# A change to a kernel

A Trainium2 kernel in Tile. Each change is traced through the code before it is run; then its result is given, and at the end why.

## The inputs

From the reference program:

~~~python
D_MODEL = 1024
BATCH = 1
SEQ = 512
DEPTH = 2
CHUNK = 64
N_A_LAYERS = DEPTH // 2
N_B_LAYERS = DEPTH - N_A_LAYERS
HEAD_DIM = 64
N_MIX_HEADS = (3 * D_MODEL // 4) // HEAD_DIM
D_MIX = N_MIX_HEADS * HEAD_DIM
N_MEM_HEADS = 4
D_MEMQ = D_MODEL - D_MIX
N_MEM = 256
LORA_W = 64
LORA_A = 64
LORA_V = 32
LORA_G = 128
LN_X_EPS = 64e-5
RMS_EPS = 1e-6
LEFT_CHUNKS = 8
BAND = (LEFT_CHUNKS + 1) * CHUNK
PAD_LEN = LEFT_CHUNKS * CHUNK
REL_CLIP = 256
REL_TABLE = CHUNK + REL_CLIP
D_FF = 256 * ((8 * D_MODEL // 3 + 255) // 256)
CONV_W = 3
kernel_name = 'hybrid_rwkv7_chunkattn_yoco_mem'
~~~

## The kernel

This version passes the check below. Parts that the changes do not touch are left out, as marked.

~~~python
import math
from contextlib import ExitStack
import numpy as np
import concourse.bass as bass
import concourse.tile as tile
from concourse import mybir
from concourse._compat import with_exitstack
F32 = mybir.dt.float32
F32R = mybir.dt.float32r
AF = mybir.ActivationFunctionType
ALU = mybir.AluOpType
AX = mybir.AxisListType
I32 = mybir.dt.int32
PSUM = bass.MemoryType.PSUM
P = 128
S = 512
KD = 8
NPAIR = 6
NFF = 22
NMEM = 256
NCH = 8
RMS_EPS = 1e-6
LN_X_EPS = 64e-5
_VEC = [
# ... lines 25 to 33 left out
VOFF = {}
# ... lines 35 to 38 left out
NVEC = _o
_CST = [("ident", 128), ("ones_d", 2), ("blk1", 128), ("blkc", 128), ("hs1", 2), ("hsm", 2),
        ("m1", 128), ("i64", 64), ("x0", 128)]
COFF = {}
# ... lines 43 to 46 left out
NCST = _o
# ... lines 48 to 50 left out
    def put(name, a):
        o, n = COFF[name]
        c[:, o:o + n] = a
    i = np.arange(P)
    same = (i[:, None] // 64) == (i[None, :] // 64)
# ... lines 56 to 69 left out
def weave(gens, tc=None):
    live = [[g[0], float(g[1]), 0.0, 0.0, g[2] if len(g) > 2 else 0, None] for g in gens]
    now = 0.0
    while live:
        free = [e for e in live if e[5] is None or e[5]()]
        ready = [e for e in free if e[3] <= now]
        if not ready:
            now = min(e[3] for e in free)
            continue
        e = min(ready, key=lambda x: x[2] / x[1])
        e[5] = None
        try:
# ... lines 82 to 86 left out
        if callable(y):
            e[5] = y
            continue
        cost, wait = y if isinstance(y, tuple) else (y, 0)
        now += cost
        e[2] += cost
        e[3] = now + wait
@with_exitstack
def trunk_kernel(ctx, tc, A, out):
    nc = tc.nc
    PE, V, SC, GP = nc.tensor, nc.vector, nc.scalar, nc.gpsimd
    cp = ctx.enter_context(tc.tile_pool(name="cp", bufs=1))
    wp = ctx.enter_context(tc.tile_pool(name="wp", bufs=3))
    dp = ctx.enter_context(tc.tile_pool(name="dp", bufs=1, space=bass.MemoryType.DRAM))
    banks = {}
    def open_banks(stack, **n):
        for k, b in n.items():
            banks[k] = stack.enter_context(tc.tile_pool(name="ps" + k, bufs=b, space=PSUM))
    open_banks(ctx, D=2)
    cst = cp.tile([P, NCST], F32, name="cst")
    vec = cp.tile([P, NVEC], F32, name="vec")
    r1h = cp.tile([P, KD, S], F32R, name="r1h", tag="r1h")
    r1l = cp.tile([P, KD, S], F32R, name="r1l", tag="r1l")
    acc = cp.tile([P, S], F32, name="acc")
    rho = cp.tile([P, S], F32, name="rho")
    rc = cp.tile([P, 4], F32, name="rc")
    def C(name, lo=0, n=None):
        o, w = COFF[name]
        return cst[:, o + lo:o + lo + (w if n is None else n)]
    def Vc(name, i):
        return vec[:, VOFF[name][0] + i:VOFF[name][0] + i + 1]
    def ps_d(shape=(P, S)):
        return banks["D"].tile(list(shape), F32, name="psd", tag="psd")
    def ps_s(shape=(P, S)):
        return banks["S"].tile(list(shape), F32, name="pss", tag="pss")
    def ps_l(shape=(P, S)):
        return banks["L"].tile(list(shape), F32, name="psl", tag="psl")
    def ps_f():
        return banks["F"].tile([P, S], F32, name="psf", tag="psf")
    def ups():
        return ps_s((P, 8, 64))
    def open_tmp(stack, n):
        banks["tmp"] = stack.enter_context(tc.tile_pool(name="ep", bufs=n))
    def tmp(dt=F32, shape=(P, S)):
        return banks["tmp"].tile(list(shape), dt, name="tmp", tag="tmp")
    lo_on = [0]
    def split_w(raw, n, src=None):
        hi = wp.tile([P, 1024], F32R, name="whi", tag="whi")
        lo = wp.tile([P, 1024], F32R, name="wlo", tag="wlo")
        SC.copy(hi[:, :n], raw)
        if src is not None:
            SC.activation(lo[:, :n], raw, AF.Copy, scale=-1.0)
            GP.dma_start(lo[:, :n], src, accum_op=ALU.add)
        else:
            V.tensor_tensor(lo[:, :n], raw, hi[:, :n], op=ALU.subtract)
        return hi, lo
    def load_w(src, n=1024, lo=None):
        raw = wp.tile([P, 1024], F32, name="wraw", tag="wraw", bufs=2)
        nc.sync.dma_start(raw[:, :n], src)
        return split_w(raw[:, :n], n, src if (lo_on[0] if lo is None else lo) else None)
    def mm3(ps, wh, wl, ah, al, start, stop):
        PE.matmul(ps, wh, ah, start=start, stop=False)
        PE.matmul(ps, wh, al, start=False, stop=False)
        PE.matmul(ps, wl, ah, start=False, stop=stop)
    K8 = list(range(8))
    dense_at = [None]
    def behind_dense():
        return tc.issue_after(dense_at[0].ins)
    def dense(ps, units, act, order=None, start=True, stop=True):
        ks = [(w, j, k) for w, kk in units for j, k in enumerate(kk)]
        if order is not None:
            ks = [next(q for q in ks if q[2] == k) for k in order]
        for n, ((wh, wl), j, k) in enumerate(ks):
            ah, al = act(k)
            PE.matmul(ps, wh[:, j * P:(j + 1) * P], ah, start=start and n == 0, stop=False)
            dense_at[0] = PE.matmul(ps, wh[:, j * P:(j + 1) * P], al, start=False, stop=False)
            yield 432
        for n, ((wh, wl), j, k) in enumerate(ks):
            dense_at[0] = PE.matmul(ps, wl[:, j * P:(j + 1) * P], act(k)[0], start=False,
                                    stop=stop and n == len(ks) - 1)
            if n % 2 or n == len(ks) - 1:
                yield 432 if n % 2 else 216
    def run(g):
        for y in g:
            assert not callable(y) or y()
    def pair_of(h_, l_):
        return lambda k: (h_[:, k], l_[:, k])
    def split_to(h_, l_, src):
        SC.copy(h_, src)
        V.tensor_tensor(l_, src, h_, op=ALU.subtract)
    def rsqrt_small(pool, a, n):
        r = pool.tile([P, 8], F32, name="rsq", tag="rsq")
        q = pool.tile([P, 8], F32, name="rsq2", tag="rsq2")
        V.tensor_scalar(r[:, :n].bitcast(I32), a.bitcast(I32), -0.5, 1597463007.0, op0=ALU.mult, op1=ALU.add)
        for _ in range(3):
            V.tensor_tensor(q[:, :n], r[:, :n], r[:, :n], op=ALU.mult)
            V.scalar_tensor_tensor(q[:, :n], q[:, :n], -0.5, a, op0=ALU.mult, op1=ALU.mult)
            V.scalar_tensor_tensor(r[:, :n], q[:, :n], 1.5, r[:, :n], op0=ALU.add, op1=ALU.mult)
        return r
    def norm_tile(src, m, gain, h_, l_):
        sq = acc if m == 0 else tmp()
        SC.activation(sq[:], src, AF.Square)
        if m:
            V.tensor_tensor(acc[:], acc[:], sq[:], op=ALU.add)
        if gain is not None:
            scaled_split(src, m, gain, h_, l_)
    def scaled_split(src, m, gain, h_, l_):
        return (SC.activation(h_[:, m], src, AF.Copy, scale=Vc(gain, m)),
                V.scalar_tensor_tensor(l_[:, m], src, Vc(gain, m), h_[:, m], op0=ALU.mult, op1=ALU.subtract))
    norm_at = [None]
    def norm_steps(acc_, rho_, n=4, rc_=None, tied=False):
        if tied:
            yield 0, 3000
        ps = ps_s()
# ... lines 201 to 203 left out
        a = cp.tile([P, 8], F32, name="rha", tag="rha")
# ... lines 205 to 209 left out
        bc = tmp()
        norm_at[0] = V.tensor_copy(bc[:, :n * P].rearrange("p (t c) -> p t c", c=P), r[:, :n].unsqueeze(2).to_broadcast([P, n, P]))
        pt = ps_s()
        for t in range(n):
# ... lines 214 to 216 left out
    def norm_rho(*args):
        run(norm_steps(*args))
    def mem_attention(l, score, cost, dst, pr_tile, pt_tile):
        prs, pts = {}, {}
        def rows(f, hh):
            st = cp.tile([P, 16], F32, name="mst", tag="mst", bufs=2)
# ... lines 223 to 239 left out
        def turn(f, hh):
            for kt in range(2):
                ps = ps_s()
                for qt in range(4):
                    o = (qt % 2) * 256 + kt * P
                    PE.transpose(ps[:, qt * P:(qt + 1) * P], prs[f, hh, qt // 2][:, o:o + P], C("ident"))
                yield 430
                t_ = pts[f, hh, kt] = pt_tile(f, hh, kt)
                SC.copy(t_, ps[:])
        def values(f):
            pso = ps_s()
            for kt in range(2):
                for hh in range(2):
                    hs = slice(hh * 64, hh * 64 + 64)
                    PE.matmul(pso[hs, :], vm[l][:, kt, (f * 2 + hh) * 64:(f * 2 + hh + 1) * 64], pts[f, hh, kt],
                              start=kt == 0, stop=kt == 1)
            yield 1720
            dst(f, pso)
        for f in range(2):
            for hh in range(2):
                yield from rows(f, hh)
                n = f * 2 + hh
                if n > 0:
                    yield from turn((n - 1) // 2, (n - 1) % 2)
                if n == 2:
                    yield from values(0)
        yield from turn(1, 1)
        yield from values(1)
    def mem_cost(score):
        return 2 * (2 * (2 * score + 2 * 430) + 1720)
    def out_ahead(l, act, order, n, pre):
        for m in range(n):
            w = load_w(A["w_out"][l, m])
            ps = ps_d()
            pre.append((w, ps))
            yield from dense(ps[:], [(w, K8)], act, order=order, stop=False)
    def out_proj(l, act, gain, h_, l_, xT, order, pre=(), done=()):
        for m in range(KD):
            if m < len(pre):
                w, ps = pre[m]
                run(dense(ps[:], [(w, K8)], act, order=[k for k in order if k not in done], start=False))
            else:
                w = load_w(A["w_out"][l, m])
                ps = ps_f() if m in (2, 3) else ps_d()
                run(dense(ps[:], [(w, K8)], act, order=order))
            V.tensor_tensor(xT[:, m], xT[:, m], ps[:], op=ALU.add)
            norm_tile(xT[:, m], m, gain, h_, l_)
    PLAIN_RAW, BY_SEVEN = 6, (6, 7, 8, 10, 11, 12, 14, 15, 16, 18, 19)
    T1, T3, T2, T4 = range(4)
    def normed(k4, l, hp, xT, Nh, Nl, Mh, Ml):
        x2 = [tmp() for _ in range(2)]
        for u in range(2):
            k = k4 + 4 * u
            V.scalar_tensor_tensor(x2[u][:], xT[:, k], Vc(f"ln2_{l}", k), rho[:], op0=ALU.mult, op1=ALU.mult)
            split_to(Nh[:, k], Nl[:, k], x2[u][:])
        q = lambda i: x2[i // 2][:, i % 2 * 256:i % 2 * 256 + 256]
        su = hp.tile([P, 7, S], F32, name="raw", tag="raw", bufs=2)[:].rearrange("p a s -> p (a s)")[:, 0:1024]
        s_ = [su[:, i * 256:(i + 1) * 256] for i in range(4)]
        V.tensor_tensor(s_[T1], q(1), q(0), op=ALU.subtract)
        V.tensor_tensor(s_[T3], q(1), q(3), op=ALU.subtract)
        V.tensor_tensor(s_[T2], q(3), s_[T1], op=ALU.subtract)
        V.tensor_tensor(s_[T4], q(2), s_[T2], op=ALU.subtract)
        split_to(*(t[:, 2 * k4:2 * k4 + 2].rearrange("p a s -> p (a s)") for t in (Mh, Ml)), su)
    def ffn(l, hp, U, M, N, new_u, xT, after, last=None):
        (Uh, Ul), (Mh, Ml), (Nh, Nl) = U, M, N
        sp = hp.tile([P, 7, S], F32, name="sp", tag="sp")
        hid32 = {j: sp[:, j] for j in range(6)}
        def conv(g, j):
            c = tmp()
            SC.activation(c[:], g, AF.Identity, scale=Vc(f"cw2_{l}", j), bias=Vc(f"cb_{l}", j))
            conv_rest(c, g, j)
            return c
        def conv_rest(c, g, j):
            V.scalar_tensor_tensor(c[:, 1:S], g[:, 0:S - 1], Vc(f"cw1_{l}", j), c[:, 1:S], op0=ALU.mult, op1=ALU.add)
            V.scalar_tensor_tensor(c[:, 2:S], g[:, 0:S - 2], Vc(f"cw0_{l}", j), c[:, 2:S], op0=ALU.mult, op1=ALU.add)
            SC.activation(c[:], c[:], AF.Gelu)
        def plain(j, act, normed_):
            wg = load_w(A["ffn_in"][l, j, 0])
            wv = load_w(A["ffn_in"][l, j, 1])
            pg = ps_f()
            run(dense(pg[:], [(wg, K8)], act))
            pv = ps_f()
            run(dense(pv[:], [(wv, K8)], act))
            if normed_:
                c = conv(pg[:], j)
                V.tensor_tensor(hid32[j], pv[:], c[:], op=ALU.mult)
                return
            g = tmp()
            V.tensor_tensor(g[:], pg[:], rho[:], op=ALU.mult)
            c = conv(g[:], j)
            v = tmp()
            V.tensor_tensor(v[:], pv[:], rho[:], op=ALU.mult)
            V.tensor_tensor(hid32[j], v[:], c[:], op=ALU.mult)
        XN = lambda k0, h: [tuple(t[:, k0 + k, h * 256:h * 256 + 256] for t in (Nh, Nl)) for k in range(4)]
        XT = lambda i: [tuple(t[:, 2 * k + i // 2, i % 2 * 256:i % 2 * 256 + 256] for t in (Mh, Ml)) for k in range(4)]
        def prod(ps, w, x):
            (wh, wl), o = w
            for k in range(4):
                for n in range(2):
                    PE.matmul(ps, wh[:, o + k * P:o + k * P + P], x[k][n], start=k == n == 0, stop=False)
            for k in range(4):
                PE.matmul(ps, wl[:, o + k * P:o + k * P + P], x[k][0], start=False, stop=k == 3)
        def seven(j):
            raw = hp.tile([P, 7, S], F32, name="raw", tag="raw", bufs=2)
            g_, v_ = A["ffn_in"][l, j, 0], A["ffn_in"][l, j, 1]
            G1, S2, V2, G2, S3, S1, V1 = range(7)
            S4 = V1
            for o, src in ((V1, v_[:, 0:S]), (G1, g_[:, 0:S]), (V2, v_[:, S:2 * S]), (G2, g_[:, S:2 * S])):
                nc.sync.dma_start(raw[:, o], src)
            V.tensor_tensor(raw[:, S3:S1 + 1], raw[:, G1:V2 + 1:2], raw[:, V1:V1 + 1].to_broadcast([P, 2, S]), op=ALU.add)
            V.tensor_tensor(raw[:, S2], raw[:, S1], raw[:, G1], op=ALU.add)
            two = lambda o: split_w(raw[:, o:o + 2].rearrange("p a s -> p (a s)"), 1024)
            w_g1s2, w_s3s1, w_v2g2 = two(G1), two(S3), two(V2)
            V.tensor_tensor(raw[:, S4], raw[:, S2], raw[:, G2], op=ALU.add)
            w_s4 = split_w(raw[:, S4], S)
            h1, h2 = slice(0, 256), slice(256, 512)
            f1, f2, f3, f4 = (ps_f() for _ in range(4))
            g, c, v = tmp(), tmp(), tmp()
            prod(f1[:, h1], (w_g1s2, 0), XN(0, 0))
            SC.copy(g[:, h1], f1[:, h1])
            prod(f2[:, h1], (w_g1s2, S), XT(T2))
            V.tensor_tensor(g[:, h2], g[:, h1], f2[:, h1], op=ALU.subtract)
            prod(f1[:, h2], (w_s3s1, 0), XT(T3))
            V.tensor_tensor(c[:, h1], f1[:, h2], g[:, h2], op=ALU.subtract)
            prod(f3[:, h2], (w_s3s1, S), XT(T1))
            prod(f3[:, h1], (w_v2g2, 0), XT(T4))
            V.tensor_tensor(g[:, h2], g[:, h2], f3[:, h2], op=ALU.subtract)
            V.tensor_tensor(v[:].rearrange("p (a s) -> p a s", a=2), c[:, h1].unsqueeze(1).to_broadcast([P, 2, 256]),
                            f3[:].rearrange("p (a s) -> p a s", a=2), op=ALU.add)
            prod(f4[:, h1], (w_v2g2, S), XN(4, 0))
            prod(f4[:, h2], (w_s4, 0), XN(4, 1))
            V.tensor_tensor(g[:], g[:], f4[:], op=ALU.add)
            SC.activation(c[:], g[:], AF.Identity, scale=Vc(f"cw2_{l}", j), bias=Vc(f"cb_{l}", j))
            conv_rest(c, g[:], j)
            V.tensor_tensor(hid32[j], v[:], c[:], op=ALU.mult)
        hid = {}
        def halves(j, h, lo):
            hid[j] = h, lo
            split_to(h, lo, hid32[j])
        for j in range(PLAIN_RAW):
            plain(j, pair_of(Uh, Ul), False)
            if j < 4:
                normed(j, l, hp, xT, Nh, Nl, Mh, Ml)
        u32 = [new_u(i, F32) for i in range(2)]
        for j in range(6, NFF):
            hid32[j] = u32[(j - 6) // 8][:, (j - 6) % 8]
        for j in range(PLAIN_RAW, NFF):
            if j in BY_SEVEN:
                seven(j)
            else:
                plain(j, pair_of(Nh, Nl), True)
            if j == NFF - 2:
                hl = [hp.tile([P, 7, S], F32R, name="hl", tag="raw", bufs=2) for _ in range(2)]
                for k in range(8, 15):
                    halves(k, hl[0][:, k - 8], hl[1][:, k - 8])
        for k in range(8):
            halves(k, Mh[:, k], Ml[:, k])
        uh = new_u(0, F32R)
        sl = hp.tile([P, 7, S], F32R, name="sl", tag="sp")
        for k in range(15, NFF):
            halves(k, uh[:, k - 15], sl[:, k - 15])
        for m in range(KD):
            us = []
            for lo, n in ((8, 7), (0, 8), (15, 7)):
                us.append((load_w(A["ffn_out"][l, m][:, lo * P:(lo + n) * P], n * P), list(range(lo, lo + n))))
            if m == KD - 1 and last is not None:
                last(us, lambda k: hid[k])
                break
            ps = ps_d()
            run(dense(ps[:], us, lambda k: hid[k]))
            V.tensor_tensor(xT[:, m], xT[:, m], ps[:], op=ALU.add)
            after(m)
    top, bot = slice(0, 64), slice(64, 128)
    HS = (top, bot)
    actx = ExitStack()
    open_banks(actx, S=4, L=2)
    open_tmp(actx, 6)
    lp = actx.enter_context(tc.tile_pool(name="lp", bufs=1))
    kmT0 = lp.tile([P, 2, NMEM], F32, name="kmT0")
    vm0 = lp.tile([P, 2, 256], F32, name="vm0")
    vm = {0: vm0}
    kv1 = dp.tile([2, P, 2, 256], F32, name="kv1", tag="kv1")
    gsh = lp.tile([P, S], F32R, name="gsh")
    gsl = lp.tile([P, S], F32R, name="gsl")
    zw = lp.tile([P, S], F32R, name="zw")
    E = lp.tile([P, NCH, 65], F32, name="E")
    Tt3 = lp.tile([P, 3, NCH, 64], F32, name="Tt3")
    Tts = [Tt3[:, n_] for n_ in range(3)]
    om = lp.tile([P, 18], F32, name="om")
    blk1 = lp.tile([P, P], F32R, name="blk1")
    zs = lp.tile([P, S], F32R, name="zs")
    kneg = lp.tile([P, 6], F32, name="kneg")
    oka, kah = (lp.tile([P, 6], F32, name=n_) for n_ in ("oka", "kah"))
    aw0h = lp.tile([P, 12], F32, name="aw0h")
    Xs = [lp.tile([P, 8, 16], F32, name="Xs" + "ab"[n_]) for n_ in range(2)]
    kp = actx.enter_context(tc.tile_pool(name="kp", bufs=1))
    def kt_(name, shape=(P, S), bufs=None, dt=F32):
        if bufs is None:
            return kp.tile(list(shape), dt, name=name, tag=name)
        return kp.tile(list(shape), dt, name=name, tag=name, bufs=bufs)
    def flat(t, n):
        return t[:].rearrange("p a b c -> p (a b c)").rearrange("p (m s) -> p m s", m=n)
    def bc8(ap):
        return ap.unsqueeze(1).to_broadcast([P, 8, 64])
    def lora_load(idx):
        raw = wp.tile([P, 1024], F32, name="wraw", tag="wraw", bufs=2)
        nc.sync.dma_start(raw[:], A["lora"][idx])
        return raw
    nc.sync.dma_start(vec[:, 0:24], A["vec"][:, 0:24])
    xs = [Tt3[:, 0:2].rearrange("p m c t -> p m (c t)"),
          kt_("MQ", (P, 8, 128))[:].rearrange("p a b -> p (a b)").rearrange("p (m s) -> p m s", m=2)]
    xs += [flat(kt_("AR", (P, NCH, 2, 64), bufs=2), 2) for _ in range(2)]
    lraw = wp.tile([P, 1024], F32, name="wraw", tag="wraw", bufs=2)
    for m in range(KD):
        nc.sync.dma_start(xs[m // 2][:, m % 2], A["xT"][:, m])
        if m in (0, 2):
            u = slice(m * 256, m * 256 + 512)
            nc.sync.dma_start(lraw[:, u], A["lora"][0][:, u])
    nc.sync.dma_start(vec[:, 24:], A["vec"][:, 24:])
    kraw = wp.tile([P, 1024], F32, name="wraw", tag="wraw", bufs=2)
    nc.sync.dma_start(kraw[:], A["wA"][1])
    nc.sync.dma_start(cst, A["cst"])
    zeros = tmp()
    GP.memset(zeros[:, 0:256], 0.0)
    idle = ps_d()
    for _ in range(6):
        PE.matmul(idle[:, 0:256], zeros[:, 0:P], zeros[:, 0:256], start=True, stop=True)
    GP.memset(acc[:, 0:1], 0.0)
    SC.activation(acc[:, 0:1], acc[:, 0:1], AF.Tanh)
    GP.memset(E[:, :, 0:1], 1.0)
    hact = pair_of(r1h, r1l)
    mh, ml = (flat(kt_("ML", (P, 2, NCH, 192), bufs=2), 12)[:, 0:8].bitcast(F32R) for _ in range(2))
    macc = kt_("W", (P, 8, 64))[:].rearrange("p c t -> p (c t)")
    mrc = lp.tile([P, 4], F32, name="mrc")
    def lora_split(idx, raw, parts=1):
        hi, lo = zip(*((wp.tile([P, 1024], F32R, name="whi", tag="whi"), wp.tile([P, 1024], F32R, name="wlo", tag="wlo"))
                       for _ in range(2)))
        mraw = flat(kt_("KB", (P, NCH, 3, 64), bufs=2), 1)[:, 0, 0:1024]
        r3 = raw[:].rearrange("p (k f) -> p k f", k=8)
        m3 = mraw.rearrange("p (k f) -> p k f", k=8)
        n = 8 // parts
        for k in range(0, 8, n):
            s = slice(k * P, (k + n) * P)
            SC.copy(hi[0][:, s], raw[:, s])
            yield
            for nm, f0, f1 in ([("mux_w", 0, 64), ("mux_a", 64, 128)] if idx == 0 else [("mux_g", 0, 128)]):
                o = VOFF[nm][0] + k
                V.tensor_tensor(m3[:, k:k + n, f0:f1], r3[:, k:k + n, f0:f1],
                                vec[:, o:o + n].unsqueeze(2).to_broadcast([P, n, f1 - f0]), op=ALU.mult)
            SC.copy(hi[1][:, s], mraw[:, s])
            yield
        V.tensor_tensor(lo[0][:], raw[:], hi[0][:], op=ALU.subtract)
        V.tensor_tensor(lo[1][:], mraw, hi[1][:], op=ALU.subtract)
        yield list(zip(hi, lo))
    ls = lora_split(0, lraw, 2)
    for m in range(KD):
# ... lines 496 to 498 left out
    with tc.issue_after(last_x[0].ins), tc.issue_after(last_x[1].ins):
        lw = next(ls)
        kw = split_w(kraw[:], 1024)
        for m in range(KD):
            sq = acc if m == 0 else tmp()
# ... lines 504 to 518 left out
    for t_ in Tts:
        for h in range(2):
            GP.memset(t_[h * 64 + 32:h * 64 + 64, :, 0:32], 0.0)
    def lora_pair(idx, w, wm):
        pa, pb = ps_l(), ps_l()
        two = dense(pa[:], [(w, K8)], hact), dense(pb[:], [(wm, K8)], hact)
        for n in (0, 0, 1, 1) + (0, 1) * 6 + (0,) * 4 + (1,) * 4 if idx == 0 else (0,) * 12 + (1,) * 12:
            yield next(two[n])
        b_ = tmp()
        V.tensor_tensor(b_[:], pb[:], rho[:], op=ALU.mult)
        z = tmp()
        V.tensor_tensor(z[:], pa[:], rho[:], op=ALU.mult)
        V.tensor_tensor(z[:], z[:], b_[:], op=ALU.subtract)
        V.tensor_tensor(z[:, 1:S], z[:, 1:S], b_[:, 0:S - 1], op=ALU.add)
        if idx == 0:
            SC.activation(z[0:64, :], z[0:64, :], AF.Tanh)
            SC.copy(zw[0:64, :], z[0:64, :])
            SC.copy(zs[64:128, :], z[64:128, :])
            V.tensor_tensor(zw[64:128, :], z[0:64, :], zw[0:64, :], op=ALU.subtract)
            V.tensor_tensor(zs[0:64, :], z[64:128, :], zs[64:128, :], op=ALU.subtract)
        else:
            SC.activation(z[:], z[:], AF.Tanh, scale=0.5)
            V.tensor_scalar(z[:], z[:], 0.5, 0.5, op0=ALU.mult, op1=ALU.add)
            split_to(gsh[:], gsl[:], z[:])
    def mem_kv():
        for l in range(2):
# ... lines 545 to 551 left out
            for u in range(2):
                wh, wl = load_w(A["w_memv"][l, u])
                for j in range(4):
                    k = u * 4 + j
                    for t in range(2):
                        ws = slice(j * 256, (j + 1) * 256)
                        ts = slice(t * P, (t + 1) * P)
                        pt = ps[t][:, :256]
                        PE.matmul(pt, mh[:, k, ts], wh[:, ws], start=k == 0, stop=False)
                        PE.matmul(pt, ml[:, k, ts], wh[:, ws], start=False, stop=False)
                        PE.matmul(pt, mh[:, k, ts], wl[:, ws], start=False, stop=k == 7)
                    yield 650
            for t in range(2):
                SC.activation(vm_[:, t], ps[t][:, :256], AF.Copy, scale=mrc[:, t:t + 1])
            if l:
                nc.sync.dma_start(kv1[0], km)
                nc.sync.dma_start(kv1[1], vm_)
    MEMKV_COST = 2 * (16 * 648 + 8 * 650) + 600
    def c3(ap):
        return ap.rearrange("p (c t) -> p c t", c=NCH)
    I64 = COFF["i64"][0]
    def head_rsqrt(sq, sel, fix, bank, tied=False):
        ps = bank()
# ... lines 575 to 581 left out
        bc = tmp()
        V.tensor_copy(bc[:].rearrange("p (g c) -> p g c", c=64), r[:].unsqueeze(2).to_broadcast([P, 8, 64]))
        pt = bank()
        for t in range(4):
            PE.transpose(pt[:, t * P:(t + 1) * P], bc[:, t * P:(t + 1) * P], C("ident"))
        yield pt
    U = [(c, h, HS[h], HS[1 - h]) for c in range(NCH) for h in range(2)]
    MC = 16 * 80
    d2s = [dp.tile([2, 8, 2, 4, NCH, 32], F32, name="d2" + "ab"[n_], tag="d2" + "ab"[n_]) for n_ in range(2)]
    def prepare(i, T):
        weight = lambda j: load_w(A["wA"][i * 3 + j], lo=i > 1 or (i == 1 and j == 2))
        if i:
            T["w"] = weight(1)
        wa = kt_("wa", (P, 2, P))
        for h in range(2):
            nc.sync.dma_start(wa[HS[h]], A["wa2"][i].rearrange("p (a f) -> p a f", a=2))
        wah = kt_("wah", (P, 2, P), dt=F32R)
        wal = kt_("wal", (P, 2, P), dt=F32R)
# ... lines 600 to 607 left out
        sig = tmp()
        SC.activation(sig[:], pz[:], AF.Tanh, scale=0.5, bias=aw0h[:, 6 + i:7 + i])
        V.tensor_scalar(sig[:], sig[:], 0.5, 0.5, op0=ALU.mult, op1=ALU.add)
        th = kt_("a")
        SC.activation(th[:], pa[:], AF.Tanh, scale=0.5, bias=aw0h[:, i:i + 1])
        def proj(j, nm, nxt):
            w = T.pop("w")
            if nxt is not None:
                T["w"] = weight(nxt)
            ps = ps_d()
            yield from dense(ps[:], [(w, K8)], hact)
            p_ = tmp()
            V.tensor_tensor(p_[:], ps[:], rho[:], op=ALU.mult)
            d = kt_("v", bufs=2) if nm == "v" else kt_("krv", bufs=2)
            SC.activation(d[:], p_[:], AF.Copy, scale=om[:, j * 6 + i:j * 6 + i + 1])
            V.scalar_tensor_tensor(d[:, 1:S], p_[:, 0:S - 1], Vc("mu_" + nm, i), d[:, 1:S], op0=ALU.mult, op1=ALU.add)
            T[nm] = d
        dE = kt_("dE", (P, NCH), bufs=3)
        Ei = kt_("Ei")
        KB = kt_("KB", (P, NCH, 3, 64), bufs=2)
        AR = kt_("AR", (P, NCH, 2, 64), bufs=2)
# ... lines 629 to 632 left out
        def decay():
            cum = tmp()
            V.tensor_tensor_scan(cum[:], acc[:], sig[:], 0.0, op0=ALU.mult, op1=ALU.add)
            SC.activation(E[:, :, 1:65], c3(cum[:]), AF.Exp, scale=-math.exp(-0.5))
            SC.copy(dE[:], E[:, :, 64])
            SC.activation(Ei[:], cum[:], AF.Exp, scale=math.exp(-0.5))
            yield 0
        def keys():
            k = T["k"]
            SC.activation(kn[:], k[:], AF.Copy, scale=kneg[:, i:i + 1])
            sq = tmp()
            SC.activation(sq[:], kn[:], AF.Square)
            hr = head_rsqrt(sq, "hs1", lambda o, p: V.tensor_scalar(o, p, 1e-24, None, op0=ALU.max), ps_s, i < NPAIR - 1)
            yield next(hr)
            pr_ = next(hr)
# ... lines 648 to 652 left out
            f = tmp()
            SC.activation(f[:], th[:], AF.Identity, scale=kah[:, i:i + 1], bias=oka[:, i:i + 1])
            V.tensor_tensor(kh[:], k[:], f[:], op=ALU.mult)
            T["keys"] = V.tensor_tensor(KB[:, :, 0, :], c3(kh[:]), c3(Ei[:]), op=ALU.mult)
# ... lines 657 to 661 left out
            d1 = dp.tile([2, 4, NCH, 16, 16], F32, name="d1", tag="d1", bufs=2)
            for u in range(4):
                rw = slice(u * 32, u * 32 + 32)
                SC.copy(Lc[rw], psl[rw, :, u % 2 * 32:u % 2 * 32 + 32])
                for b_ in range(2):
                    o = u * 32 + b_ * 16
                    nc.sync.dma_start(d1[b_, u].rearrange("c i s -> i c s"), Lc[o:o + 16, :, b_ * 16:b_ * 16 + 16])
            T["scores"] = pe, SC.copy(KB[:, :, 2, :], KB[:, :, 0, :])
            Lr = kt_("Lr", (P, 16, 16))
            for g in range(2):
                for b_ in range(2):
                    o = g * 64 + b_ * 32
                    nc.sync.dma_start(Lr[o:o + 32], d1[b_].rearrange("u c i s -> (u c) i s"))
            X, X0 = Xs[i % 2], C("x0").rearrange("p (m i) -> p m i", i=16)
            for q in range(15):
                k, n = q // 2 + 1, 15 - q
                L1 = Lr[:, q + 1:, q:q + 1]
                if q == 0:
                    u = kt_("Xu", (P, 120))
                    uv = u[:].rearrange("p (m i) -> p m i", i=15)
                    V.tensor_tensor(uv, L1.rearrange("p i o -> p o i").to_broadcast([P, 8, 15]),
                                    X0[:, :, 0:1].to_broadcast([P, 8, 15]), op=ALU.mult)
                    V.tensor_tensor(X[:, :, 1:], X0[:, :, 1:], uv, op=ALU.add)
                    continue
# ... lines 686 to 691 left out
                uv = u[:, 0:k * n].rearrange("p (m i) -> p m i", i=n)
                V.tensor_tensor(uv, L1.rearrange("p i o -> p o i").to_broadcast([P, k, n]),
                                X[:, 0:k, q:q + 1].to_broadcast([P, k, n]), op=ALU.mult)
                V.tensor_tensor(X[:, 0:k, q + 1:], X[:, 0:k, q + 1:], uv, op=ALU.add)
            d2 = d2s[i % 2]
            for g in range(2):
                for b_ in range(2):
                    o = g * 64 + b_ * 32
                    nc.sync.dma_start(d2[b_, :, g, :, :, b_ * 16:b_ * 16 + 16].rearrange("m u c i -> (u c) m i"),
                                      X[o:o + 32])
            Tc = kt_("Tc", (P, NCH, 32))
            for u in range(4):
                T["sent"] = nc.sync.dma_start(Tc[u * 32:u * 32 + 32], d2[:, :, :, u].rearrange("b m g c i -> (b m g) c i"))
            T.update(Lc=Lc, Tc=Tc)
            yield MC
# ... lines 707 to 721 left out
        at = {1: decay(), n0: kk, n0 + 3: kk, n0 + 6: kk, n0 + 8: bo}
# ... lines 723 to 732 left out
    PREP_COST = 24 * 648 + 860 + 700 + 430 + MC + 430
    def front(i, T, nxt=None):
        v, KB, AR, Tt, Lc, Tc = c3(T["v"][:]), T["KB"], T["AR"], T["Tt"], T["Lc"], T["Tc"]
        ML = kt_("ML", (P, 2, NCH, 192), bufs=2)
        for c4 in range(2):
# ... lines 738 to 743 left out
            for h in range(2):
                V.tensor_tensor(ML[:, h, c4 * 4:c4 * 4 + 4, 0:128], ps[h][:],
                                C("m1").unsqueeze(1).to_broadcast([P, 4, 128]), op=ALU.mult)
            yield 1000
        Rq = kt_("Rq", (P, 8, 64), bufs=2)
        SC.copy(Rq[:], AR[:, :, 1, :])
        VT = kt_("VT", (P, 3, NCH, 64), bufs=2)
        def rows_kb():
            ps = [ups(), ups()]
            for c in range(8):
                for h in range(2):
                    PE.transpose(ps[h][:, c], KB[HS[h], c, 1 - h:3 - h].rearrange("p s t -> p (s t)"),
                                 cst[HS[h], I64:I64 + 64])
            for h in range(2):
                SC.copy(ML[:, h, :, 128:192], ps[h][:])
        def rows_av():
            ps = [ups(), ups()]
            for c in range(8):
                for h in range(2):
                    PE.matmul(ps[h][HS[h], c], AR[HS[h], c, 0], cst[HS[h], I64:I64 + 64], start=True, stop=True)
                for h in range(2):
                    PE.matmul(ps[h][HS[1 - h], c], v[HS[h], c], C("blkc", h * 64, 64)[HS[h]], start=True, stop=True)
            for h in range(2):
                SC.copy(VT[:, h], ps[h][:])
# ... lines 768 to 771 left out
        if nxt is not None:
            yield lambda: "scores" in nxt
        else:
            yield 0, 9000
        def tied():
            order = ExitStack()
            for ins in (dense_at[0],) if nxt is None else (nxt["keys"], *nxt["scores"]):
                order.enter_context(tc.issue_after(ins.ins))
            return order
# ... lines 781 to 785 left out
        ps = ps_s((P, 8, 16))
# ... lines 787 to 795 left out
        Y = kt_("Y", (P, NCH, 16))
        with tied():
            SC.copy(Y[:], ps[:])
            for u in range(4):
                rw = slice(u * 32, u * 32 + 32)
                tt = SC.copy(Tt[rw, :, u % 2 * 32:u % 2 * 32 + 32], Tc[rw])
                if nxt is None and u == 0:
                    tc.keep_in_program_order(tt)
        yield 200, 600
        ps = ps_s((P, 8, 16))
# ... lines 806 to 816 left out
    FRONT_COST = 2 * 1000 + 1000 + 3 * 800
    def own_tiles():
        return (kt_("W", (P, 8, 64)), kt_("MQ", (P, 8, 128)), kt_("X", (P, 8, 32)), kt_("Tl", (P, NCH, 32)),
                kt_("g2h", (P, P), dt=F32R), kt_("g2l", (P, P), dt=F32R), ps_l)
    def other_tiles():
        ar = kt_("AR", (P, NCH, 2, 64), bufs=2)[:].rearrange("p c s t -> p (c s t)")
        part = lambda o, n: ar[:, o:o + 8 * n].rearrange("p (c t) -> p c t", c=8)
        mq = kt_("KB", (P, NCH, 3, 64), bufs=2)[:].rearrange("p c s t -> p (c s t)")[:, 0:1024]
        mq = mq.rearrange("p (c t) -> p c t", c=8)
        g = kt_("Lr", (P, 2, P), dt=F32R)
        return part(0, 64), mq, part(512, 32), part(768, 32), g[:, 0], g[:, 1], ps_d
    def back(i, T, dst, tiles=own_tiles, go=None):
        Rq, dE, bon, ML, VT, Tt = (T[n] for n in ("Rq", "dE", "bon", "ML", "VT", "Tt"))
        W, MQ, X5, Tl, g2h, g2l, bank = tiles()
        for lo in (slice(0, 32), slice(64, 96)):
            V.transpose(Tl[lo], Tt[lo, :, 0:32])
        ps = ups()
        for c, h, ap, vp in U:
            lo, hi_ = slice(h * 64, h * 64 + 32), slice(h * 64 + 32, h * 64 + 64)
            PE.matmul(ps[hi_, c, 0:32], ML[lo, h, c, 32:64], Tl[lo, c], start=True, stop=True,
                      tile_position=(h * 64, h * 64 + 32))
        for h in range(2):
# ... lines 839 to 841 left out
        ps = ups()
# ... lines 843 to 846 left out
        ps = ups()
        for c, h, ap, vp in U:
            lo, hi_ = slice(h * 64, h * 64 + 32), slice(h * 64 + 32, h * 64 + 64)
            PE.matmul(ps[lo, c, 0:32], X5[hi_, c], Tt[hi_, c, 32:64], start=True, stop=True,
                      tile_position=(h * 64 + 32, h * 64))
        for h in range(2):
            lo = slice(h * 64, h * 64 + 32)
            SC.copy(Tt[lo, :, 32:64], ps[lo, :, 0:32])
        yield 650, 400
        for c4 in (slice(0, 4), slice(4, 8)):
# ... lines 857 to 866 left out
        for c4 in (slice(0, 4), slice(4, 8)):
            ps = ps_s((P, 4, 128))
            for c in range(c4.start, c4.stop):
                for h in range(2):
                    PE.matmul(ps[HS[h], c % 4], W[HS[h], c], ML[HS[h], h, c, 64:192], start=True, stop=True)
            V.tensor_tensor(MQ[:, c4, 64:128], ps[:, :, 64:128], C("i64").unsqueeze(1).to_broadcast([P, 4, 64]), op=ALU.add)
            V.tensor_tensor(MQ[:, c4, 0:64], ps[:, :, 0:64], Rq[:, c4], op=ALU.add)
            yield 1100
        g2 = tmp(F32, (P, P))
        nc.sync.dma_start(g2, A["g2"][i])
        psg = ups()
        for c, h, ap, vp in U:
            PE.matmul(psg[ap, c], ML[:, h, c, 128:192], VT[:, h, c], start=True, stop=True)
        V.tensor_tensor(G, psg[:], dE[:].unsqueeze(2).to_broadcast([P, NCH, 64]), op=ALU.mult)
        SC.copy(St[:, 1], G[:, 0])
        yield MC
# ... lines 883 to 903 left out
        tc.keep_in_program_order(SC.copy(g2h[:], g2[:]))
        V.tensor_tensor(g2l[:], g2[:], g2h[:], op=ALU.subtract)
        yield 0, 1700
        hr = head_rsqrt(sq, "hsm", lambda o, p: V.tensor_scalar(o, p, LN_X_EPS, None, op0=ALU.add), ps_s)
        yield next(hr)
        pr_ = next(hr)
# ... lines 910 to 913 left out
        V.tensor_tensor(yc[:], yc[:], pr_[:], op=ALU.mult)
        SC.activation(yc[:], yc[:], AF.Identity, scale=Vc("lnx_w", i), bias=Vc("lnx_b", i))
        V.tensor_tensor(yc[:], yc[:], bon[:], op=ALU.add)
        dst(i, yc, pg)
        yield 1080
    BACK_COST = 2 * 650 + 2 * MC + 4 * 1100 + 1700 + 6 * 150 + 7 * 150 + 700 + 1080
    mixd = dp.tile([4, P, S], F32, name="mixd", tag="mixd")
    def dst_mix(i, yc, pg):
        V.tensor_tensor(yc[:], yc[:], pg[:], op=ALU.mult)
        if i < 4:
            nc.sync.dma_start(mixd[i], yc[:])
        else:
            split_to(r1h[:, i], r1l[:, i], yc[:])
    def q_mem(src, act, qm):
        for f in range(2):
            w = load_w(src(f))
            ps = ps_d()
            yield from dense(ps[:], [(w, K8)], act)
            V.scalar_tensor_tensor(qm[f], ps[:], 0.125, rho[:], op0=ALU.mult, op1=ALU.mult)
    def dst_mem(f, pso):
        SC.copy(r1h[:, 6 + f], pso[:])
        V.tensor_tensor(r1l[:, 6 + f], pso[:], r1h[:, 6 + f], op=ALU.subtract)
    def flush_mix():
        for m in range(4):
            t_ = tmp()
            with tc.issue_after(Ts[NPAIR - 1]["sent"].ins):
                nc.sync.dma_start(t_[:], mixd[m])
            split_to(r1h[:, m], r1l[:, m], t_[:])
            yield 1
    def chain(*gs_):
        for g in gs_:
            yield from g
    def lora_one():
        with tc.issue_after(norm_at[0].ins):
            *_, lw_ = lora_split(1, lora_load(1))
        yield from lora_pair(1, *lw_)
    lora0 = lora_pair(0, *lw)
    for _ in range(20):
# ... lines 952 to 954 left out
    norm_rho(acc, rho[:])
    GP.memset(acc[:], 1.0)
    GP.memset(acc[:, 0:S:64], 0.0)
    run(lora0)
    first = prepare(0, Ts[0])
    for _ in range(5):
        next(first)
    memT = [flat(kt_("AR", (P, NCH, 2, 64), bufs=2), 4) for _ in range(2)]
    for u in range(2):
        nc.sync.dma_start(memT[u], A["memT"][:, 4 * u:4 * u + 4])
    with tc.issue_after(norm_at[0].ins):
        for m in range(KD):
# ... lines 967 to 970 left out
        for m in range(KD):
            src = memT[m // 4][:, m % 4]
            SC.activation(mh[:, m], src, AF.Copy, scale=Vc("mem_norm", m))
            V.scalar_tensor_tensor(ml[:, m], src, Vc("mem_norm", m), mh[:, m], op0=ALU.mult, op1=ALU.subtract)
    zero = tmp()
    GP.memset(zero[:, 0:256], 0.0)
    for d_ in d2s:
        nc.sync.dma_start(d_[:].rearrange("b m g u c i -> (b m g u) (c i)"), zero[:, 0:256])
# ... lines 979 to 991 left out
    def score_a(ps, f, hh, qc):
        PE.matmul(ps, qmA[f][HS[hh], qc], kmT0[HS[hh], f], start=True, stop=True)
# ... lines 994 to 996 left out
    def later(ns):
        yield 0, ns
    def told(g, n):
        yield from g
        over.add(n)
    def ahead():
        yield lambda: "mem" in over and "state" in Ts[NPAIR - 1]
        yield from out_ahead(0, act1, AHEAD, 2, pre)
    AHEAD = [0, 1, 2, 3, 4, 6, 7]
# ... lines 1006 to 1014 left out
    mid = ctx.enter_context(tc.tile_pool(name="mid", bufs=1))
    xT = mid.tile([P, KD, S], F32, name="xT")
    r2h = mid.tile([P, KD, S], F32R, name="r2h")
    r2l = mid.tile([P, KD, S], F32R, name="r2l")
# ... lines 1019 to 1022 left out
    open_banks(fctx, S=2, F=4)
    open_tmp(fctx, 6)
    hp = fctx.enter_context(tc.tile_pool(name="hpA", bufs=1))
    def new_h(i, dt):
        return hp.tile([P, KD, S], dt, name="u" + "hl"[i], tag="u" + "hl"[i])
# ... lines 1028 to 1034 left out
    with ExitStack() as bctx:
        open_banks(bctx, S=6)
        open_tmp(bctx, 4)
        bp = bctx.enter_context(tc.tile_pool(name="bp", bufs=1))
        ap_ = bctx.enter_context(tc.tile_pool(name="ap", bufs=2))
        mixb = dp.tile([KD, P, S], F32, name="mixb", tag="mixb")
        kmT1, vm1 = (bp.tile([P, 2, 256], F32, name=n_) for n_ in ("kmT1", "vm1"))
        vm[1] = vm1
        nc.sync.dma_start(kmT1, kv1[0])
        nc.sync.dma_start(vm1, kv1[1])
        def put_aside(m, src):
            t_ = tmp()
            SC.copy(t_[:], src)
            nc.sync.dma_start(mixb[m], t_[:])
        def take_back(*ms):
            for m in ms:
                yield lambda: (m if m < 4 else f"m{m - 6}") in done
                t_ = tmp()
                nc.sync.dma_start(t_[:], mixb[m])
                split_to(r2h[:, m], r2l[:, m], t_[:])
                yield 1
# ... lines 1056 to 1058 left out
        LAG = 3
        UNITS = [0, 1, "m0", "m1", 2, 3, 4, 5]
        def after_unit(i, n):
            at = UNITS.index(i) - n
            return lambda: at < 0 or UNITS[at] in done
        def q_proj(i, T, unit=None):
            yield after_unit(i if unit is None else unit, 3)
            w = load_w(A["wB"][i])
            ps = ps_d()
            yield from dense(ps[:], [(w, K8)], act2)
            q = tmp()
            V.scalar_tensor_tensor(q[:], ps[:], 0.125, rho[:], op0=ALU.mult, op1=ALU.mult)
            qs = ap_.tile([P, 2, S], F32R, name="qs", tag="qs", bufs=3)
            for h in range(2):
                SC.copy(qs[HS[h], h], q[HS[h]])
                V.tensor_tensor(qs[HS[1 - h], h], q[HS[h]], qs[HS[h], h], op=ALU.subtract)
            T["q"] = qs
        def k_proj(i, T):
# ... lines 1077 to 1082 left out
            ks = ap_.tile([P, 2, S], F32R, name="ks", tag="ks")
            kl = ap_.tile([P, 2, S], F32R, name="kl", tag="kl")
# ... lines 1085 to 1091 left out
        def v_proj(g):
            yield lambda: g < 2 or 2 * g - 3 in done
            vS[g] = ap_.tile([P, 4, 256], F32, name="vS", tag="vS")
# ... lines 1095 to 1108 left out
        def attention(i, T):
            yield lambda: "k" in T and i // 2 in vS
            qs, (ks, kl) = T["q"], T["k"]
            big = [ap_.tile([P, S], F32, name="big", tag="big", bufs=3) for hh in range(2)]
# ... lines 1113 to 1115 left out
            pts = [ap_.tile([P, 4, S], F32, name="ptT", tag="ptT", bufs=3) for hh in range(2)]
            sbs = {}
            def rows(hh, qt):
                n = (qt + 1) * P
                st = ap_.tile([P, 4], F32, name="st", tag="st", bufs=6)
# ... lines 1121 to 1125 left out
                sb = sbs[hh, qt] = ap_.tile([P, S], F32, name="sb", tag="sb", bufs=4)
# ... lines 1127 to 1131 left out
            def turn(hh, qt):
                n = (qt + 1) * P
                pst_ = ps_s()
                for kt in range(qt + 1):
                    PE.transpose(pst_[:, kt * P:(kt + 1) * P], sbs[hh, qt][:, kt * P:(kt + 1) * P], C("ident"))
                yield n * 0.85
                SC.copy(pts[hh][:, 0:qt + 1, qt * P:(qt + 1) * P], pst_[:, :n].rearrange("p (a b) -> p a b", b=P))
# ... lines 1139 to 1157 left out
        ATT_COST = 2 * 1280 * 1.7 + 2300
# ... lines 1159 to 1162 left out
        def pt_tile(f, hh, kt):
            if f not in ptB:
                ptB[f] = ap_.tile([P, 4, S], F32, name="ptT", tag="ptT", bufs=3)
            return ptB[f][:, hh * 2 + kt]
        Tm = [{}, {}]
        def mem_qk(f):
            yield from q_proj(6 + f, Tm[f], f"m{f}")
            yield after_unit(f"m{f}", 2)
            ks = ap_.tile([P, 2, S], F32R, name="ks", tag="ks")
            kl = ap_.tile([P, 2, S], F32R, name="kl", tag="kl")
            for h in range(2):
                SC.copy(ks[HS[h], h, :NMEM], kmT1[HS[h], f])
                SC.copy(ks[HS[1 - h], h, :NMEM], kmT1[HS[h], f])
                for rows_ in HS:
                    V.tensor_tensor(kl[rows_, h, :NMEM], kmT1[HS[h], f], ks[HS[h], h, :NMEM], op=ALU.subtract)
            Tm[f]["k"] = ks, kl
        def score_b(ps, f, hh, qc):
            ks, kl = Tm[f]["k"]
            PE.matmul(ps, Tm[f]["q"][:, hh, qc], ks[:, hh, :NMEM], start=True, stop=False)
            PE.matmul(ps, Tm[f]["q"][:, hh, qc], kl[:, hh, :NMEM], start=False, stop=True)
        def dst_memb(f, pso):
            put_aside(6 + f, pso[:])
            done.add(f"m{f}")
        def wait_for(c):
            yield c
        memB = mem_attention(1, score_b, 430, dst_memb,
                             lambda hh, q2: ap_.tile([P, S], F32, name="sb", tag="sb", bufs=4), pt_tile)
        pre = []
        att = [attention(i, Tb[i]) for i in range(NPAIR)]
        weave([(chain(*att[:2], wait_for(lambda: "k" in Tm[1]), memB, *att[2:]), NPAIR * ATT_COST + mem_cost(430)),
               (chain(*qk(1), mem_qk(0), mem_qk(1), v_proj(1), *qk(2), *qk(3), v_proj(2), q_proj(4, Tb[4]),
                      q_proj(5, Tb[5]), take_back(0, 1), k_proj(4, Tb[4]), take_back(2, 6, 7), k_proj(5, Tb[5]),
# ... lines 1195 to 1197 left out
    with ExitStack() as fctx:
        open_banks(fctx, S=2, F=4)
        open_tmp(fctx, 6)
        hp = fctx.enter_context(tc.tile_pool(name="hpB", bufs=1))
        out_proj(1, act2, "ln2_1", r1h, r1l, xT, [0, 1, 2, 6, 7, 3, 4, 5], pre, [0, 1, 2, 6, 7, 3])
        norm_rho(acc, rho[:])
        def after(m):
            norm_tile(xT[:, m], m, None, None, None)
            SC.activation(xT[:, m], xT[:, m], AF.Copy, scale=Vc("ln_f", m))
        def finish(us, hid):
            m = KD - 1
            hts = (slice(0, 256), slice(256, 512))
            def half(u):
                ps = pss[u] = ps_d((P, 256))
                yield from dense(ps[:], us, lambda k: tuple(t[:, hts[u]] for t in hid(k)))
            def store(u):
# ... lines 1214 to 1223 left out
                for g in range(0, KD, 4):
                    o = wp.tile([P, 1024], F32, name="wraw", tag="wraw", bufs=2)
# ... lines 1226 to 1233 left out
        def new_r1(i, dt):
            return cp.tile([P, KD, S], dt, name=("r1h", "r1l")[i], tag=("r1h", "r1l")[i])
        nh_, nl_ = (hp.tile([P, KD, S], F32R, name=n_, tag=n_) for n_ in ("nh", "nl"))
        ffn(1, hp, (r1h, r1l), (r2h, r2l), (nh_, nl_), new_r1, xT, after, finish)
def _wtile(w, nf=P):
    nk = w.shape[0] // P
    nm = w.shape[1] // nf
    return np.ascontiguousarray(w.reshape(nk, P, nm, nf).transpose(2, 1, 0, 3).reshape(nm, P, nk * nf))
def _vtile(w):
    n = w.shape[1] // 256
    return np.ascontiguousarray(w.reshape(2, 4, P, n, 256).transpose(3, 0, 2, 1, 4).reshape(n, 2, P, 1024))
def _cols(v):
    return v.reshape(-1, P).T
def layout(i):
    g = {k: np.asarray(v) for k, v in i.items()}
    A = {}
# ... lines 1250 to 1267 left out
    lo = np.concatenate([g["a_w1"][0], g["a_a1"][0], g["a_g1"][0]], axis=1)
    A["lora"] = _wtile(lo)
    pair = lambda w: np.ascontiguousarray(w.reshape(-1, 6, P).transpose(1, 0, 2))
# ... lines 1271 to 1277 left out
        t = _wtile(g["ffn_in"][l])
# ... lines 1279 to 1287 left out
def kernel(**inputs):
# ... lines 1289 to 1292 left out
    A = layout(inputs)
    nc = _bacc.Bacc("TRN2", target_bir_lowering=False, num_devices=1)
    arrays, aps = {}, {}
    for name, a in A.items():
        arrays[f"in_{name}_dram"] = a
        aps[name] = nc.dram_tensor(f"in_{name}_dram", a.shape, _mybir.dt.from_np(a.dtype), kind="ExternalInput").ap()
    out = nc.dram_tensor("out_0_dram", (P, KD, S), F32, kind="ExternalOutput").ap()
# ... lines 1300 to 1305 left out
~~~

## The check

Each version is built for the chip and then run in the instruction-level simulator with its race detector on. The run must end, and the outputs must be finite and agree with the reference within bounds. A version can fail by a data race, a semaphore race, a deadlock, NaN or inf, wrong values, a read of memory that it has not written, or a refusal by the build. The simulator fills memory that was never written with NaN and refuses most reads of bytes that still belong to an earlier tile. Tile gives a tile its slot at its first write; tiles of one tag take their slots in the order in which the code first writes them, while other ready work may be reordered; a deadlock over slots is found when the kernel is built.

## Change 1, to the kernel above

~~~diff
--- before.py
+++ after.py
@@ -284,7 +284,7 @@
                 run(dense(ps[:], [(w, K8)], act, order=order))
             V.tensor_tensor(xT[:, m], xT[:, m], ps[:], op=ALU.add)
             norm_tile(xT[:, m], m, gain, h_, l_)
-    PLAIN_RAW, BY_SEVEN = 6, (6, 7, 8, 10, 11, 12, 14, 15, 16, 18, 19)
+    PLAIN_RAW, BY_SEVEN = 6, tuple(range(6, 22))
     T1, T3, T2, T4 = range(4)
     def normed(k4, l, hp, xT, Nh, Nl, Mh, Ml):
         x2 = [tmp() for _ in range(2)]
@@ -332,43 +332,52 @@
             V.tensor_tensor(hid32[j], v[:], c[:], op=ALU.mult)
         XN = lambda k0, h: [tuple(t[:, k0 + k, h * 256:h * 256 + 256] for t in (Nh, Nl)) for k in range(4)]
         XT = lambda i: [tuple(t[:, 2 * k + i // 2, i % 2 * 256:i % 2 * 256 + 256] for t in (Mh, Ml)) for k in range(4)]
-        def prod(ps, w, x):
+        def prod(ps, w, x, start=True, stop=True):
             (wh, wl), o = w
             for k in range(4):
                 for n in range(2):
-                    PE.matmul(ps, wh[:, o + k * P:o + k * P + P], x[k][n], start=k == n == 0, stop=False)
+                    PE.matmul(ps, wh[:, o + k * P:o + k * P + P], x[k][n], start=start and k == n == 0, stop=False)
             for k in range(4):
-                PE.matmul(ps, wl[:, o + k * P:o + k * P + P], x[k][0], start=False, stop=k == 3)
+                PE.matmul(ps, wl[:, o + k * P:o + k * P + P], x[k][0], start=False, stop=stop and k == 3)
         def seven(j):
             raw = hp.tile([P, 7, S], F32, name="raw", tag="raw", bufs=2)
             g_, v_ = A["ffn_in"][l, j, 0], A["ffn_in"][l, j, 1]
-            G1, S2, V2, G2, S3, S1, V1 = range(7)
+            second = A["ffn_in"][l, j].rearrange("a p s -> p a s")[:, :, S:2 * S]
+            G1, S2, G2, V2, S3, S1, V1 = range(7)
             S4 = V1
-            for o, src in ((V1, v_[:, 0:S]), (G1, g_[:, 0:S]), (V2, v_[:, S:2 * S]), (G2, g_[:, S:2 * S])):
+            nc.sync.dma_start(raw[:, G2:V2 + 1], second)
+            for o, src in ((V1, v_[:, 0:S]), (G1, g_[:, 0:S])):
                 nc.sync.dma_start(raw[:, o], src)
-            V.tensor_tensor(raw[:, S3:S1 + 1], raw[:, G1:V2 + 1:2], raw[:, V1:V1 + 1].to_broadcast([P, 2, S]), op=ALU.add)
+            flat2 = lambda o: raw[:, o:o + 2].rearrange("p a s -> p (a s)")
+            hi = wp.tile([P, 1024], F32R, name="whi", tag="whi")
+            lo = wp.tile([P, 1024], F32R, name="wlv", tag="wraw", bufs=2)
+            SC.copy(hi[:], flat2(G2))
+            SC.activation(lo[:], flat2(G2), AF.Copy, scale=-1.0)
+            GP.dma_start(lo[:].rearrange("p (a s) -> p a s", a=2), second, accum_op=ALU.add)
+            w_g2v2 = hi, lo
+            V.tensor_tensor(raw[:, S3:S1 + 1], raw[:, G1:V2 + 1:3], raw[:, V1:V1 + 1].to_broadcast([P, 2, S]), op=ALU.add)
             V.tensor_tensor(raw[:, S2], raw[:, S1], raw[:, G1], op=ALU.add)
-            two = lambda o: split_w(raw[:, o:o + 2].rearrange("p a s -> p (a s)"), 1024)
-            w_g1s2, w_s3s1, w_v2g2 = two(G1), two(S3), two(V2)
-            V.tensor_tensor(raw[:, S4], raw[:, S2], raw[:, G2], op=ALU.add)
+            two = lambda o: split_w(flat2(o), 1024)
+            w_g1s2, w_s3s1 = two(G1), two(S3)
+            V.scalar_tensor_tensor(raw[:, S4], raw[:, S2], -1.0, raw[:, G2], op0=ALU.mult, op1=ALU.subtract)
             w_s4 = split_w(raw[:, S4], S)
             h1, h2 = slice(0, 256), slice(256, 512)
-            f1, f2, f3, f4 = (ps_f() for _ in range(4))
+            f1, f2, f3 = (ps_f() for _ in range(3))
             g, c, v = tmp(), tmp(), tmp()
-            prod(f1[:, h1], (w_g1s2, 0), XN(0, 0))
+            prod(f1[:, h1], (w_g1s2, 0), XN(0, 0), True, False)
             SC.copy(g[:, h1], f1[:, h1])
             prod(f2[:, h1], (w_g1s2, S), XT(T2))
             V.tensor_tensor(g[:, h2], g[:, h1], f2[:, h1], op=ALU.subtract)
-            prod(f1[:, h2], (w_s3s1, 0), XT(T3))
-            V.tensor_tensor(c[:, h1], f1[:, h2], g[:, h2], op=ALU.subtract)
-            prod(f3[:, h2], (w_s3s1, S), XT(T1))
-            prod(f3[:, h1], (w_v2g2, 0), XT(T4))
-            V.tensor_tensor(g[:, h2], g[:, h2], f3[:, h2], op=ALU.subtract)
+            prod(f2[:, h2], (w_s3s1, 0), XT(T3))
+            V.tensor_tensor(c[:, h1], f2[:, h2], g[:, h2], op=ALU.subtract)
+            prod(f3[:, h2], (w_s3s1, S), XT(T1), True, False)
+            prod(f3[:, h1], (w_g2v2, S), XT(T4), False, False)
             V.tensor_tensor(v[:].rearrange("p (a s) -> p a s", a=2), c[:, h1].unsqueeze(1).to_broadcast([P, 2, 256]),
                             f3[:].rearrange("p (a s) -> p a s", a=2), op=ALU.add)
-            prod(f4[:, h1], (w_v2g2, S), XN(4, 0))
-            prod(f4[:, h2], (w_s4, 0), XN(4, 1))
-            V.tensor_tensor(g[:], g[:], f4[:], op=ALU.add)
+            prod(f1[:, h1], (w_g2v2, 0), XN(4, 0), False, True)
+            SC.copy(g[:, h1], f1[:, h1])
+            prod(f3[:, h2], (w_s4, 0), XN(4, 1), False, True)
+            V.tensor_tensor(g[:, h2], g[:, h2], f3[:, h2], op=ALU.subtract)
             SC.activation(c[:], g[:], AF.Identity, scale=Vc(f"cw2_{l}", j), bias=Vc(f"cb_{l}", j))
             conv_rest(c, g[:], j)
             V.tensor_tensor(hid32[j], v[:], c[:], op=ALU.mult)
~~~

### Trace

1. The diff, in its order.
   - `BY_SEVEN` grows from eleven tiles to `tuple(range(6, 22))`. Tiles 9, 13, 17, 20 and 21 move from `plain` to `seven`.
   - `prod` gains `start` and `stop`, which act on PSUM accumulation groups.
   - In `seven`, the order in `raw` becomes G1=0, S2=1, G2=2, V2=3, S3=4, S1=5, V1=6. G2 and V2 arrive in one DMA from `second`.
   - The G2/V2 weights are split by hand: `hi` from tag `whi`, `lo` as `wlv` in tag `wraw` (2 slots), finished by an accumulating GpSimd DMA.
   - S4 changes sign.
   - `f4` goes. `f1[:, h1]` and `f3[:, h2]` are continued after reads, and `f3[:, h1]` starts without a start flag.

2. Indices. `raw[:, G1:V2 + 1:3]` is `0:4:3`, that is columns 0 and 3, G1 and V2. Adding V1 gives S3 = G1+V1 at 4 and S1 = V2+V1 at 5, the same sums as before. `flat2(G1)` covers 0 and 1 (G1, S2), `flat2(S3)` covers 4 and 5, and `flat2(G2)` covers 2 and 3. `second` is `[P, 2, S]` with a=0 gate and a=1 value, matching G2 then V2. Every column has a writer before its first reader, and S4 replaces V1 only after V1 was read into S3 and S1.

3. Algebra. With B11 = q(0), B12 = q(1), B21 = q(2), B22 = q(3), the gate's first half is G1·B11 + G2·B21. The new `prod(f1[:, h1], (w_g2v2, 0), XN(4, 0), False, True)` adds the second term in PSUM. For the second half, `g[:, h2]` holds G1·B11 − S2·T2, and f3's h2 half ends as S1·T1 + S4·B22. S4 is now −S2 − G2, so the final subtract gives G1·B11 − S2·T2 − S1·T1 + (S2+G2)·B22, as before. `v` reads f3 while h2 holds only S1·T1, which is what it needs.
   Does a tile moved from `plain` need host data prepared specially? Expanded in the stored blocks, `seven` yields G·x and V·x for whatever is stored, which is what `plain` computes. The left-out lines of `layout` do not decide this.

4. Accumulation bits. `f3[:, h2]` starts with the flag and clears its whole bank. `f3[:, h1]` follows without it, so the first matmul overwrites and later ones add, as the Trainium skill's PSUM page states for disjoint columns in one bank. The S4 product then adds to h2, whose bits are still set because no flagged write intervened. In f1 only h1 is used, so nothing clears it between its two parts. In f2, h1 is complete before h2's flag, and that flag clears bits and leaves data.
   Can h1 of f3 overtake h2's clear? Tile keeps two TensorE accesses of one bank in queue order, so it cannot.

5. Reads in mid-group. `SC.copy(g[:, h1], f1[:, h1])` reads f1 before the continuing matmuls; the `v` add reads f3 before the S4 product. Each later write is a write after read on the same tile and bank, for which Tile emits waits. The same PSUM page allows a synchronised read of a partial sum.

6. The accumulating DMA. `SC.activation(lo[:], flat2(G2), AF.Copy, scale=-1.0)` writes all 1024 columns of `lo`; then `GP.dma_start(..., accum_op=ALU.add)` adds the DRAM original. This is the form of `split_w` with `src`, issued from GpSimd as accumulation requires. `lo` is 4 KiB like `wraw`, so the tag does not grow.

7. Slots of `whi`, 3 in all. One `seven` first-writes four in order: g2v2, g1s2, s3s1, s4. The fourth waits for a release. g1s2 is done after `prod(f2[:, h1], (w_g2v1...` is not the line; the line is `prod(f2[:, h1], (w_g1s2, S), XT(T2))`. Even if g2v2's slot were the one awaited, its last reader is the second f1 product, which needs the f1 copy but nothing from s4. Other ScalarE work may be scheduled ahead of the waiting copy, so no cycle forms. `psf` needs 3 of 4 slots; `tmp` needs 3 of 6.

8. Slots of `raw`, `bufs=2`. `seven(j)` takes one per call: `raw = hp.tile([P, 7, S], F32, name="raw", tag="raw", bufs=2)`. The same tag serves `hl = [hp.tile([P, 7, S], F32R, name="hl", tag="raw", bufs=2) for _ in range(2)]`, taken when `j == NFF - 2`, that is j = 20, after that tile's own work.
   First trips: `seven(6)` and `seven(7)` follow `normed`'s four short uses; each raw is freed after its splits. A middle trip, j = 13, does the same. At j = 20, `seven(20)` takes a raw, then `halves(8..14)` write hl[0] and hl[1], which fill both slots as the older raws are released.
   In the passing code tiles 20 and 21 are plain, so no `raw` tile is written after hl. Now j = 21 calls `seven(21)`, whose first write, `nc.sync.dma_start(raw[:, G2:V2 + 1], second)`, comes after hl in the code order of this tag. When is an hl slot freed?

9. The life of hl. `hid[8..14]` point into hl[0] and hl[1]. Their readers are the `ffn_out` products, for every m from 0 to 7, with units `(8, 7), (0, 8), (15, 7)`. Each hl is released only after the last m.
   The third unit contains k = 21. `halves(21, ...)` reads `hid32[21]`, written by the last line of `seven(21)`, which needs its `raw`.
   Could PE run all hl reads first and free hl before k = 21? Each m needs a `ps_d()` bank, and `D=2`. m = 0 and m = 1 hold both banks until their products, k = 21 included, are finished and added to `xT`. m = 2 therefore cannot start, and its hl reads cannot happen.

10. The cycle is closed: `seven(21)`'s raw waits for an hl slot; hl waits for the reads of m = 2 to 7; those wait for a `psd` bank; the bank waits for k = 21; k = 21 waits for `seven(21)`. It depends on no timing, since tiles of one tag are first written in code order, and it arises already in the layer-0 call of `ffn`.

11. Weighing. The algebra, the PSUM bits, the reads in mid-group and the new weight split all close. Extra rounding from five more tiles in the seven-product form is only a possible concern and would show much later. The `raw` tag cycle is certain on every schedule and is met while slots are assigned at build. The forecast is a deadlock over slots, from `BY_SEVEN` now including 21 while hl already occupies both `raw` slots.

Verdict before the run: it deadlocks (chance of passing: 3 in 100).

### Result

The version deadlocked.

~~~text
DeadlockException: Deadlock detected!
Tile uh_7768 (needed by I-7770, InstTensorCopy from kernel.py::175) is waiting for a slot of tag 'uh' (without tag= or offset=, a tile's tag is its name) of pool 'hpA' (bufs=1); all of that tag's slots are held by uh_5734.
Tile raw_7627 (needed by I-7628, InstDMACopy from kernel.py::348) is waiting for a slot of tag 'raw' (without tag= or offset=, a tile's tag is its name) of pool 'hpA' (bufs=2); all of that tag's slots are held by hl_7611, hl_7612.
If the tiles on a line above must be live at the same time, raise bufs= for their tag or give some of them another tag.
  line 1309, in kernel: with _tile.TileContext(nc) as tc:
~~~

## Trying a fix

Steps 8 to 10 found it: raw_7627 is `seven(21)`'s tile, held off by hl_7611 and hl_7612. The uh_7768 line follows: uh_5734 awaits `halves(6)` and `halves(7)`, whose `Mh` columns await `seven(21)`. `hl` must come after the last `raw`.

~~~diff
--- before.py
+++ after.py
@@ -398,5 +398,5 @@
             else:
                 plain(j, pair_of(Nh, Nl), True)
-            if j == NFF - 2:
+            if j == NFF - 1:
                 hl = [hp.tile([P, 7, S], F32R, name="hl", tag="raw", bufs=2) for _ in range(2)]
                 for k in range(8, 15):
~~~

After `seven(21)` no `raw` tile follows in that call, and both older ones are freed by splits that need nothing from `hl`. Then `Mh`, `uh` and `sl` can be written in turn. No tile is added, so space is unchanged. What remains unproved by a run is the change itself: partial sums read in open groups of `f1` and `f3`, and the rounding of five more seven-product tiles. These leave a moderate risk. Chance of passing: 80 in 100.

The patched version stopped with an error in the simulator.

~~~text
RuntimeError: Attempt to read from psum tensor psf_5760 but that data is in the middle of an accumulation group. 
~~~

### A second try, on top of the first

The slot deadlock is gone: the build finished, and a fault it hid now shows. The message names a `psf` tile, likely the first `f1` of `seven`. `prod(f1[:, h1], ..., True, False)` issues twelve matmuls, none with `stop`, and `SC.copy(g[:, h1], f1[:, h1])` then reads. The same slip stands in `f3`: both products lack `stop`, and `v` reads the whole tile; `h1` also lacks a start. Step 5's licence is the chip's, while the check refuses such reads. Here each product is given its own closed group before it is read. Three banks hold six halves: `f1[:, h2]` is free for G2, and `f2[:, h1]`, already read, can take S4. This keeps three banks and needs no closed group to be continued; only the additions return to VectorE.

~~~diff
--- before.py
+++ after.py
@@ -365,5 +365,5 @@
             f1, f2, f3 = (ps_f() for _ in range(3))
             g, c, v = tmp(), tmp(), tmp()
-            prod(f1[:, h1], (w_g1s2, 0), XN(0, 0), True, False)
+            prod(f1[:, h1], (w_g1s2, 0), XN(0, 0))
             SC.copy(g[:, h1], f1[:, h1])
             prod(f2[:, h1], (w_g1s2, S), XT(T2))
@@ -371,12 +371,13 @@
             prod(f2[:, h2], (w_s3s1, 0), XT(T3))
             V.tensor_tensor(c[:, h1], f2[:, h2], g[:, h2], op=ALU.subtract)
-            prod(f3[:, h2], (w_s3s1, S), XT(T1), True, False)
-            prod(f3[:, h1], (w_g2v2, S), XT(T4), False, False)
+            prod(f3[:, h2], (w_s3s1, S), XT(T1))
+            prod(f3[:, h1], (w_g2v2, S), XT(T4))
+            V.tensor_tensor(g[:, h2], g[:, h2], f3[:, h2], op=ALU.subtract)
             V.tensor_tensor(v[:].rearrange("p (a s) -> p a s", a=2), c[:, h1].unsqueeze(1).to_broadcast([P, 2, 256]),
                             f3[:].rearrange("p (a s) -> p a s", a=2), op=ALU.add)
-            prod(f1[:, h1], (w_g2v2, 0), XN(4, 0), False, True)
-            SC.copy(g[:, h1], f1[:, h1])
-            prod(f3[:, h2], (w_s4, 0), XN(4, 1), False, True)
-            V.tensor_tensor(g[:, h2], g[:, h2], f3[:, h2], op=ALU.subtract)
+            prod(f1[:, h2], (w_g2v2, 0), XN(4, 0))
+            V.tensor_tensor(g[:, h1], g[:, h1], f1[:, h2], op=ALU.add)
+            prod(f2[:, h1], (w_s4, 0), XN(4, 1))
+            V.tensor_tensor(g[:, h2], g[:, h2], f2[:, h1], op=ALU.subtract)
             SC.activation(c[:], g[:], AF.Identity, scale=Vc(f"cw2_{l}", j), bias=Vc(f"cb_{l}", j))
             conv_rest(c, g[:], j)
~~~

All seven products now open and close their own groups before any read, the form the passing kernel used for two halves of one bank. `f2[:, h1]` is overwritten only after its earlier read. `g[:, h2]` subtracts S1·T1, then S4·B22 with its changed sign, so the algebra holds. No tile or slot is added. The remaining risk is the rounding of the five added tiles and the new weight split, neither yet compared with the reference. Chance of passing: 85 in 100.

The patched version passed the check.

The run confirms the moved `hl` and the closed groups together, with values in bounds; neither group edit was tested alone, and the patched version was not run on a chip. The deadlock is cured. The group edits satisfy a check stricter than the chip, and give up the change's accumulation in PSUM across reads. "`hl` must come after the last `raw`" is too strong: a separate tag would also break the cycle, if space allows.

## Why change 1 failed

The deciding rule comes from the check: tiles of one tag are first written in code order, so a later `raw` cannot pass `hl` in a tag with `bufs=2`. Before the change tiles 20 and 21 were `plain` and took no `raw`, which kept the same `hl` lines safe.

The second fault has its own rule: the simulator refuses a read of PSUM inside a group that no `stop` has closed. The Trainium skill's PSUM page allows such a read on hardware when it is synchronised. The earlier kernel was safe because every `prod` ended with `stop=k == 3` before its half was read.

On a chip. The build stops while the instructions are being ordered, so no program exists and nothing reaches a chip.

The trace in hindsight. Steps 8 to 10 decided the first failure, and they hold. The trace did not name the second waiter, `uh`. Steps 5 and 11 let the reads in mid-group close by the chip's rule, but the simulator refused one once the deadlock was gone. The patched version keeps the accumulating DMA of step 6 and the negated S4 of step 3, and its values met the bounds, rounding included. It drops the continued groups of step 4, so whether closing and then continuing them would pass was not tested. Step 3 touched on left-out `layout` lines without resting on them.

To carry over. When a change makes more loop trips use a tag, look for a long-lived tile of that tag that is first written before the last such trip. Then ask whether every slot of the tag is held by such tiles, and whether their readers depend on the trip still waiting; if both hold, there is a cycle. Check a read of a partial sum against the simulator's group rule as well as the chip's.
